# A change to a kernel

A Trainium2 kernel in raw Bass. Each change is traced through the code before it is run; then its result is given, and at the end why.

## The inputs

From the reference program:

~~~python
D_MODEL = 1024
BATCH = 1
SEQ = 512
DEPTH = 1
MEM_LEN = 256
D_MIX = D_MODEL
SSD_DIM = D_MIX // 2
SSD_HEAD_DIM = 64
SSD_HEADS = SSD_DIM // SSD_HEAD_DIM
SSD_GROUPS = 2
SSD_STATE = 64
CONV_K = 4
CHUNK = 128
SB_DIM = D_MIX - SSD_DIM
SB_HEAD_DIM = 64
SB_HEADS = SB_DIM // SB_HEAD_DIM
Q_BLOCK = 128
XA_HEADS = 4
XA_HEAD_DIM = 128
XA_DIM = XA_HEADS * XA_HEAD_DIM
D_FF = 4 * D_MODEL
EPS = 1e-5
GN = SSD_GROUPS * SSD_STATE
CONV_DIM = SSD_DIM + 2 * GN
IN_DIM = SSD_DIM + CONV_DIM + SSD_HEADS + 3 * SB_DIM
DEPTH_2 = 2
CHUNK_2 = 64
N_META = 16
N_MIXERS = 2
EPS_2 = 1e-6
GLA_HEADS = 4
GLA_KEY = D_MODEL // 2
GLA_DK = GLA_KEY // GLA_HEADS
GLA_DV = D_MODEL // GLA_HEADS
GLA_GATE_RANK = 16
GLA_TAU = 16.0
GLA_IN = 2 * GLA_KEY + 2 * D_MODEL
ATT_HEADS = 8
ATT_HEAD_DIM = D_MODEL // ATT_HEADS
KV_LATENT = 256
IDX_HEADS = 8
IDX_DIM = 64
TOPK_MAX = 256
DSA_IN = ATT_HEADS * ATT_HEAD_DIM + KV_LATENT + IDX_HEADS * IDX_DIM + IDX_DIM + IDX_HEADS
REL_BUCKETS = 32
def setup_inputs(seed=0):
    out = dict(first_inputs(seed))
    for name, value in second_inputs(seed + 1).items():
        if name != "x":
            out[name + "_2"] = value
    return out
def setup_inputs(seed=0):
    import zlib
    import numpy as np
    out = dict(_drawn_inputs(seed))
    spreads = {}
    factors = {'norm_xa_g': 8.0, 'norm_mem_g': 6.289, 'dsa_g_kv_2': 4.302}
    for name, (base, spread) in spreads.items():
        noise = np.random.default_rng([zlib.crc32(name.encode()), seed]).standard_normal(out[name].shape)
        drawn = base * np.exp(spread * noise) if base else spread * noise
        out[name] = __import__('jax').numpy.asarray(drawn.astype(out[name].dtype))
    for name, factor in factors.items():
        out[name] = (out[name] * factor).astype(out[name].dtype)
    return out
~~~

## The kernel

This version passes the check below. Parts that the changes do not touch are left out, as marked.

~~~python
from contextlib import ExitStack
import numpy as np
import concourse.bass as bass
from concourse import mybir
F32 = mybir.dt.float32
F32R = mybir.dt.float32r
ALU = mybir.AluOpType
ACT = mybir.ActivationFunctionType
AX = mybir.AxisListType
P = 128
D = 1024
KD = D // P
S1 = 512
META = 16
T2 = S1 + META
HALF = T2 // 2
# ... lines 17 to 21 left out
ATT_SCALE = 128.0 ** -0.5
# ... lines 23 to 25 left out
UNIT = 2048
# ... lines 27 to 29 left out
EPS1, EPS2 = 1e-5, 1e-6
LAYERS = [
# ... lines 32 to 37 left out
    ("ff1b", 8, 8, 2, S1, False), ("ff2b", 8, 16, 1, S1, False),
    ("a1", 1, 8, 1, T2, False), ("gq", 2, 8, 2, T2, False), ("gk", 2, 8, 5, T2, True),
# ... lines 40 to 49 stand in the diff
        self.name, self.units, self.kc, self.tpu, self.n, self.token_major = row
        self.unit0, self.tile0 = unit0, tile0
# ... lines 52 to 68 left out
def places(rows):
    out, at = {}, 0
# ... lines 71 to 76 left out
    half, exact = 16, 8
# ... lines 78 to 84 left out
def build(nc, weights, w_uk, w_uv, x_t, mem_t, meta_t, cols, consts, w_a2b, rel_t, rel_dram, out):
# ... lines 86 to 88 left out
    with ctx:
        def sb(name, shape, dt=F32, scope=ctx):
            return scope.enter_context(nc.sbuf_tensor(name, shape, dt))
# ... lines 92 to 94 left out
        def sem(name):
            if name not in sems:
                sems[name] = ctx.enter_context(nc.semaphore(name))
            return sems[name]
        h = sb("h", [P, KD, T2])
        x_hi = sb("x_hi", [P, KD, T2], F32R)
        x_lo = sb("x_lo", [P, KD, T2], F32R)
        w_raw = sb("w_raw", [P, 2, UNIT])
        w_hi = sb("w_hi", [P, 2, UNIT], F32R)
        w_lo = sb("w_lo", [P, 2, UNIT], F32R)
# ... lines 105 to 110 left out
        tmp = sb("tmp", [P, 4, T2])
        lin = [pb("lin0", [P, 2, 512]), pb("lin1", [P, 2, 512])]
        aux = pb("aux", [P, 4, 512])
        def const(name):
            return cst[:, CONSTS.index(name), :]
        def param(name, k=0, rows=P):
            return col[0:rows, col_at[name][0] + k:col_at[name][0] + k + 1]
        phase = ExitStack()
# ... lines 119 to 155 left out
        u_hi = sb("u_hi", [P, 16, T2], F32R, scope=phase)
        u_lo = sb("u_lo", [P, 16, T2], F32R, scope=phase)
# ... lines 158 to 166 left out
        g_phase = ExitStack()
        g_tok = sb("g_tok", [P, 5, S1], scope=g_phase)
# ... lines 169 to 190 stand in the diff
            name = f"{eng.engine.name}_chain"
            chains[name] = chains.get(name, 0) + 1
            ins.then_inc(sem(name), 1)
            eng.wait_ge(sem(name), chains[name])
        def half(ap):
            return ap.rearrange("p (x n) -> p x n", x=2)
        def psum_tile(slot, n):
            return lin[slot][:, :, 0:HALF] if n == T2 else lin[slot][:, 0, 0:n]
        def like_psum(ap, n):
            return half(ap) if n == T2 else ap
        def one(t, k, a, b):
            return t[:, bass.ds(k, 1), a:b].rearrange("p a n -> p (a n)")
        def wide(t, k, n):
            if n == T2:
                return t[:, bass.ds(k, 1), 0:n].rearrange("p a (x n) -> p (a x) n", x=2)
            return one(t, k, 0, n)
        def h_tile(k, n):
            return wide(h, k, n) if n == T2 else one(h, k, META, T2)
        def for_units(eng, L, body):
            if L.units >= 4 and L.units % 2 == 0 and not L.last:
                with eng.Fori(0, L.units // 2) as i:
                    body(0, i)
                    body(1, i)
            else:
                for u in range(L.units):
                    body(u % 2, u // 2)
        def split_hi(act, unit, i, tiles_before):
            s = unit % 2
            if not isinstance(tiles_before, int) or tiles_before:
# ... lines 220 to 239 stand in the diff
                if L.token_major:
                    width = UNIT // L.kc
                    starts = [0, META, META + P, META + 2 * P, META + 3 * P] if L.n == T2 else \
                        range(0, L.n, P)
                else:
                    width = P
                w = [t[:, s, :].rearrange("p (k n) -> p k n", k=L.kc) if L.kc != 6 else
                     t[:, s, 0:6 * 256].rearrange("p (k n) -> p k n", k=6) for t in (w_hi, w_lo)]
                for m in range(L.tpu):
                    slot, before, _ = L.tile(j, m, i)
                    if not isinstance(before, int) or before:
                        pe.wait_ge(sem(f"lin_taken{slot}"), before)
                    for half_n in range(2 if L.n == T2 and not L.token_major else 1):
                        for k in range(L.kc):
                            for p, (wp, xp_) in enumerate(((w[0], hi), (w[0], lo), (w[1], hi))):
                                if L.token_major:
                                    o = lin[slot][:, 0, 0:width]
                                    a, b = xp_[:, k, starts[m]:starts[m] + P], wp[:, k, 0:width]
                                else:
# ... lines 259 to 265 stand in the diff
            for_units(pe, L, unit)
        def act_evacuate(act, L, tile):
            def unit(j, i):
                next_hi(act, L, j, i)
                for m in range(L.tpu):
                    slot, _, n = L.tile(j, m, i)
                    act.wait_ge(sem("lin_done"), n + 1)
                    tile(j, i, m, slot).then_inc(sem(f"lin_taken{slot}"), 1)
# ... lines 274 to 281 stand in the diff
                for m in range(L.tpu):
# ... lines 283 to 285 left out
                    nc.vector.tensor_tensor(ht, ht, psum_tile(slot, L.n), ALU.add)\
                        .then_inc(sem(f"lin_taken{slot}"), 1)
# ... lines 288 to 292 left out
        class Norm:
            def __init__(self, name, k_tiles, n, eps, tiles, gain, hi=None, lo=None, full=None,
                         times=None, bank=0, after=None):
                self.name, self.k, self.n, self.eps = name, k_tiles, n, eps
                self.tiles, self.gain, self.hi, self.lo, self.full = tiles, gain, hi, lo, full
                self.times, self.bank, self.after = times, bank, after
                self.base = dict(norm_counts)
                for what in ("squares", "summed", "ready") + (("scaled", "hi") if full is None else ()):
                    norm_counts[what] += k_tiles
                norm_counts["root"] += 1
            def sem(self, what):
                return sem(f"norm_{what}")
            def wait(self, eng, what, n):
                eng.wait_ge(self.sem(what), self.base[what] + n)
            def sums(self):
                return aux[:, self.bank:self.bank + 2, 0:HALF] if self.n == T2 else \
                    aux[:, self.bank, 0:self.n]
        def pe_norm(pe, N):
            for k in range(N.k):
# ... lines 312 to 318 left out
                mm.then_inc(N.sem("summed"), 1)
# ... lines 320 to 335 left out
                        .then_inc(N.sem("hi"), 1)
        def dve_norm(dve, N):
# ... lines 338 to 343 left out
            for k in range(N.k):
                if N.full is not None:
                    nc.vector.scalar_tensor_tensor(N.full(k), N.tiles(k), N.gain(k), rstd[:, 0:N.n],
                                                   ALU.mult, ALU.mult).then_inc(N.sem("ready"), 1)
# ... lines 348 to 358 left out
                ins.then_inc(N.sem("scaled"), 1)
# ... lines 360 to 365 left out
        def h2(k):
            return h[:, k, :]
        def gains(name):
            return lambda k: param(name, k)
        def cols_of(t, n, first=0):
            return lambda k: t[:, first + k, 0:n]
# ... lines 372 to 383 left out
        for e in range(4):
            n_gla.append(Norm(f"n_gla{e}", 2, T2, EPS2, cols_of(go_t, T2, 2 * e),
                              lambda k, e=e: param("g_gla", 2 * e + k), cols_of(x_hi, T2, 2 * e),
                              cols_of(x_lo, T2, 2 * e), times=cols_of(r_t, T2, 2 * e), bank=2 * (e % 2),
                              after=n_gla[-1] if e else None))
# ... lines 389 to 396 stand in the diff
        def act_projections(act):
            act_evacuate(act, Z, lambda j, i, m, s: nc.scalar.activation(
                one(zs, 4 * i + 2 * j + m, 0, S1), psum_tile(s, S1), ACT.Silu))
# ... lines 400 to 403 left out
            raw, bias = lin[slot][0:8, 0, :], param("dt_bias", 0, 8)
            act.wait_ge(sem("lin_done"), n + 1)
            link(act, nc.scalar.activation(dt_row[:, 0, :], raw, ACT.Abs, bias=bias))
            nc.scalar.activation(dt_row[:, 2, :], raw, ACT.Relu, bias=bias)\
                .then_inc(sem(f"lin_taken{slot}"), 1)
# ... lines 409 to 423 left out
        def dve_projections(dve):
            dve_splits(dve, Z)
            for u in range(XBC.units):
                next_lo(dve, XBC, u % 2, u // 2)
                for m in range(2):
                    t = 2 * u + m
                    slot, before, _ = XBC.tile(u % 2, m, u // 2)
                    dve.wait_ge(sem(f"lin_taken{slot}"), before + 1)
# ... lines 432 to 469 left out
                    nc.tensor.transpose(aux[:, 1, t * P:t * P + P], conv_out[:, t, t0:t0 + P], const("ident"))
                nc.tensor.transpose(lin[1][:, 0, 0:P], conv_out[:, 4, t0:t0 + P], const("ident"))
# ... lines 472 to 561 left out
            def logits(hd, banks, only=None, stop=True):
                r, t = slice(64 * (hd % 2), 64 * (hd % 2) + 64), hd // 2
                for j in ((0, 1, 3, 2) if only is None else (only,)):
                    mm = nc.tensor.matmul(sb_bank(banks, j), k_t[r, t, P * j:P * j + P], q_t[r, t, P * j:S1],
                                          start=True, stop=stop)
                return mm
# ... lines 568 to 635 left out
            def logits(n):
                hd, t = n // 4, n % 4
                if n >= 2:
                    pe.wait_ge(sem("xa_exp"), n - 1)
                nc.tensor.matmul(aux[:, n % 2, 0:MEM], xq_t[:, hd, t * P:t * P + P], xk_t[:, hd, :],
                                 start=True, stop=True).then_inc(sem("xa_logits"), 1)
# ... lines 642 to 727 left out
        TOK = [(0, META)] + [(META + P * i, P) for i in range(4)]
# ... lines 729 to 807 left out
        def pe_gla(pe):
# ... lines 809 to 811 left out
            def new(c):
# ... lines 813 to 818 left out
                mm.then_inc(sem("gla_new"), 1)
            new(0)
            for c, (n, r0, rows) in enumerate(GCHUNK):
# ... lines 822 to 832 left out
                mm.then_inc(sem("gla_read"), 1)
        def act_gla(act):
            for c, (n, r0, rows) in enumerate(GCHUNK):
                t0 = TOK[n][0] + r0
                act.wait_ge(sem("gla_read"), c + 1)
                src = aux[:, 2 + c % 2, :].rearrange("p (f t) -> p f t", f=8)[:, :, 0:rows]
                nc.scalar.activation(go_t[:, :, t0:t0 + rows], src, ACT.Copy).then_inc(sem("gla_out"), 1)
        def dve_gla(dve):
            dve.wait_ge(sem("chunk_decay"), 1)
            for c in range(len(GCHUNK)):
# ... lines 843 to 845 left out
                for e in range(4):
                    s = gla_s[:, c % 2, e, :]
                    if c == 0:
                        ins = nc.vector.tensor_copy(s, gla_new(e))
                    else:
                        if e == 0:
                            dve.wait_ge(sem("gla_state"), 4 * c)
                        ins = nc.vector.scalar_tensor_tensor(
                            s, gla_s[:, (c - 1) % 2, e, :], chunk_decay[:, e, c:c + 1], gla_new(e),
                            ALU.mult, ALU.add)
                    ins.then_inc(sem("gla_state"), 1)
        def act_swiglu(act, L, name):
            def unit(j, i):
                next_hi(act, L, j, i)
# ... lines 860 to 869 stand in the diff
            def unit(j, i):
                next_lo(dve, L, j, i)
                t = 2 * i + j
                gate, before, _ = L.tile(j, 0, i)
# ... lines 874 to 884 stand in the diff
            for part in "ab":
                up = layer[f"up{n}{part}"]
                pe_linear(pe, up, x_hi, x_lo)
                wait_taken(pe, up)
# ... lines 889 to 894 left out
        def mlp_dve(dve, n):
            for part in "ab":
# ... lines 897 to 913 stand in the diff
            parts = ((0, HALF), (HALF, T2)) if n == 4 else ((0, KEYS[n]),)
            for x, (a, b) in enumerate(parts):
                for c in range(more):
                    o = banks[:, x, :] if n == 4 else banks
                    mm = nc.tensor.matmul(o, lhs(c), rhs(c, a, b), start=(c == 0), stop=(c == more - 1))
# ... lines 919 to 943 stand in the diff
                        act.wait_ge(sem("index_added"), step - 1)
                    b = step % 2
                    banks = lin[b][:, :, 0:HALF] if n == 4 else lin[b][:, 0, 0:KEYS[n]]
                    nc.scalar.activation(as_bank(tmp[:, b, 0:KEYS[n]], n), banks, ACT.Relu, scale=IDX_SCALE)\
                        .then_inc(sem("index_relu"), 1)
# ... lines 949 to 963 stand in the diff
                        dve.wait_ge(sem("index_added"), step)
                        ins = nc.vector.scalar_tensor_tensor(s, r, w, s, ALU.mult, ALU.add)
# ... lines 966 to 988 stand in the diff
            n_kv.wait(pe, "ready", 2)
            wait_taken(pe, AQ)
            for n, (t0, rows) in enumerate(BLOCK):
                for c in range(2):
                    at = (2 * n + c) * P
                    mm = nc.tensor.transpose(lin[at // 1024][0:rows, at % 1024 // 512, at % 512:at % 512 + P],
                                             c_t[:, c, t0:t0 + rows], const("ident"))
            mm.then_inc(sem("c_turned"), 1)
        def act_latent(act):
            act.wait_ge(sem("c_turned"), 1)
            for n, (t0, rows) in enumerate(BLOCK):
                at = 2 * n * P
                ins = nc.scalar.activation(c_tok[0:rows, n, :],
# ... lines 1002 to 1132 stand in the diff
                    return nc.scalar.activation(half(ki_t[:, :]), psum_tile(s, T2), ACT.Copy)
# ... lines 1134 to 1140 stand in the diff
            return weights[bass.ds(u, 1), :, :].rearrange("a p n -> (a p) n")
        block = ctx.enter_context(nc.Block())
        @block.sync
        def _(sp):
            sp.dma_start(h[:, :, META:T2], x_t).then_inc(sem("x_loaded"), 16)
            sp.dma_start(h[:, :, 0:META], meta_t).then_inc(sem("meta_loaded"), 16)
            sp.dma_start(cst[:, :, :], consts).then_inc(sem("consts_loaded"), 16)
            for s in range(2):
                sp.dma_start(w_raw[:, s, :], weights[s]).then_inc(sem(f"w_loaded{s}"), 16)
            with sp.Fori(1, n_units // 2) as i:
                for s in range(2):
                    sp.wait_ge(sem("w_lo_ready"), 2 * i + s - 1)
                    sp.dma_start(w_raw[:, s, :], one_unit(2 * i + s)).then_inc(sem(f"w_loaded{s}"), 16)
            if n_units % 2:
                sp.wait_ge(sem("w_lo_ready"), n_units - 2)
                sp.dma_start(w_raw[:, 0, :], weights[n_units - 1]).then_inc(sem("w_loaded0"), 16)
            n_fin2.wait(sp, "ready", 8)
            sp.dma_start(out, h[:, :, META:T2]).then_inc(sem("out_written"), 16)
            sp.wait_ge(sem("out_written"), 16)
        @block.scalar
        def _(act):
# ... lines 1162 to 1211 left out
            act.dma_start(wuk[:, :, :], w_uk).then_inc(sem("wuk_loaded"), 16)
            act.dma_start(wuv[:, :, :, :], w_uv).then_inc(sem("wuv_loaded"), 16)
            act_dsa_projections(act)
            act_index(act)
# ... lines 1216 to 1222 stand in the diff
            wait_taken(act, AOUT)
            act_norm(act, n_ffn1)
# ... lines 1225 to 1227 left out
        def _(pool):
            pool.dma_start(rel_row[:, :], rel_t).then_inc(sem("rel_loaded"), 16)
            pool.wait_ge(sem("rel_loaded"), 16)
            for s, e, b in bucket_runs()[0]:
                ins = nc.gpsimd.tensor_copy(rel_vec[:, s:e], rel_row[:, b:b + 1].broadcast_to([8, e - s]))
            ins.then_inc(sem("rel_spread"), 1)
            pool.wait_ge(sem("rel_spread"), 1)
            pool.dma_start(rel_dram, rel_vec[:, :].unsqueeze(1).broadcast_to([8, P, VEC]))\
# ... lines 1236 to 1244 stand in the diff
        def _(dve):
            nc.vector.memset(eps_t[:, 0:1], EPS1)
            nc.vector.memset(eps_t[:, 1:2], EPS2)
            nc.vector.memset(conv_in[:, :, 0:3], 0.0).then_inc(sem("started"), 1)
# ... lines 1249 to 1255 stand in the diff
            dve_stick(dve)
# ... lines 1257 to 1281 left out
            for L in (KW, QI, C_):
# ... lines 1283 to 1291 stand in the diff
            dve_norm(dve, n_fin2)
        @block.tensor
        def _(pe):
# ... lines 1295 to 1332 left out
            n_ffn0.wait(pe, "ready", 8)
# ... lines 1334 to 1345 stand in the diff
            pe_linear(pe, AOUT, x_hi, x_lo)
            pe_norm(pe, n_ffn1)
            n_ffn1.wait(pe, "ready", 8)
# ... lines 1349 to 1377 left out
        up, down = a["ffn_w_in_2"][n], a["ffn_w_out_2"][n]
# ... lines 1379 to 1384 left out
    kw = np.zeros((D, 256), ds.dtype)
# ... lines 1386 to 1440 left out
~~~

## The check

Each version is built for the chip and then run in the instruction-level simulator with its race detector on. The run must end, and the outputs must be finite and agree with the reference within bounds. A version can fail by a data race, a semaphore race, a deadlock, NaN or inf, wrong values, a read of memory that it has not written, or a refusal by the build. The simulator fills memory that was never written with NaN and refuses most reads of bytes that still belong to an earlier tile.

## Change 1, to the kernel above

~~~diff
--- before.py
+++ after.py
@@ -40,10 +40,10 @@
     ("gv", 4, 8, 5, T2, True), ("gr", 4, 8, 2, T2, False), ("g_out", 4, 8, 2, T2, False),
     ("up0a", 16, 8, 2, T2, False), ("dn0a", 8, 16, 1, T2, False),
     ("up0b", 6, 8, 2, T2, False), ("dn0b", 4, 6, 2, T2, False),
-    ("kw", 1, 8, 2, T2, False), ("qi", 2, 8, 2, T2, False), ("c", 1, 8, 2, T2, False),
-    ("aq", 4, 8, 2, T2, False), ("a_out", 4, 8, 2, T2, False),
-    ("up1a", 16, 8, 2, T2, False), ("dn1a", 8, 16, 1, T2, False),
-    ("up1b", 6, 8, 2, T2, False), ("dn1b", 4, 6, 2, T2, False),
+    ("kw", 1, 8, 2, T2, False), ("qi", 2, 8, 2, S1, False), ("c", 1, 8, 2, T2, False),
+    ("aq", 4, 8, 2, S1, False), ("a_out", 4, 8, 2, S1, False),
+    ("up1a", 16, 8, 2, S1, False), ("dn1a", 8, 16, 1, S1, False),
+    ("up1b", 6, 8, 2, S1, False), ("dn1b", 4, 6, 2, S1, False),
 ]
 class Linear:
     def __init__(self, row, unit0, tile0):
@@ -169,22 +169,25 @@
         g_phase.close()
         go_t = sb("go_t", [P, KD, T2], scope=phase)
         phase.close()
-        ki_t = sb("ki_t", [P, T2], scope=phase)
-        wi_row = sb("wi_row", [8, T2], scope=phase)
-        wi_tok = sb("wi_tok", [P, 5, 8], scope=phase)
-        qi_t = sb("qi_t", [P, 4, T2], scope=phase)
         c_t = sb("c_t", [P, 2, T2], scope=phase)
         c_tok = sb("c_tok", [P, 5, 256], scope=phase)
         scores = sb("scores", [P, 4, T2], scope=phase)
         best = sb("best", [P, 5, 8], scope=phase)
-        aq_t = sb("aq_t", [P, KD, T2], scope=phase)
+        aq_t = sb("aq_t", [P, KD, S1], scope=phase)
         rel_bias = sb("rel_bias", [P, 2, T2], scope=phase)
         wuk = sb("wuk", [P, 8, 256], scope=phase)
         wuv = sb("wuv", [P, 2, 8, P], scope=phase)
-        q_lat = sb("q_lat", [P, 2, T2], scope=phase)
-        u_t = sb("u_t", [P, 2, T2], scope=phase)
-        p_t = sb("p_t", [P, 1808], scope=phase)
-        at_stat = sb("at_stat", [P, 5, 4], scope=phase)
+        at_stat = sb("at_stat", [P, 4, 4], scope=phase)
+        index_phase = ExitStack()
+        ki_t = sb("ki_t", [P, T2], scope=index_phase)
+        wi_row = sb("wi_row", [8, T2], scope=index_phase)
+        wi_tok = sb("wi_tok", [P, 4, 8], scope=index_phase)
+        qi_t = sb("qi_t", [P, 4, S1], scope=index_phase)
+        index_phase.close()
+        q_lat = sb("q_lat", [P, 2, 2, S1], scope=phase)
+        u_t = sb("u_t", [P, 2, S1], scope=phase)
+        p_t = sb("p_t", [P, 2, 4, S1], scope=phase)
+        p_meta_t = sb("p_meta_t", [META, 2, S1], scope=phase)
         phase.close()
         chains = {}
         def link(eng, ins):
@@ -220,20 +223,20 @@
                 act.wait_ge(sem("lin_done"), tiles_before)
             act.wait_ge(sem(f"w_loaded{s}"), 16 * (unit // 2 + 1) + 16 * i)
             nc.scalar.activation(w_hi[:, s, :], w_raw[:, s, :], ACT.Copy).then_inc(sem("w_hi_ready"), 1)
-        def split_lo(dve, unit, i):
+        def split_lo(dve, unit, i, does):
             s = unit % 2
             dve.wait_ge(sem("w_hi_ready"), unit + 1 + 2 * i)
-            nc.vector.tensor_tensor(w_lo[:, s, :], w_raw[:, s, :], w_hi[:, s, :].bitcast(F32),
-                                    ALU.subtract).then_inc(sem("w_lo_ready"), 1)
+            does.tensor_tensor(w_lo[:, s, :], w_raw[:, s, :], w_hi[:, s, :].bitcast(F32),
+                               ALU.subtract).then_inc(sem("w_lo_ready"), 1)
         def next_hi(act, L, j, i):
             if L.last and 2 * i + j == L.units - 1:
                 return
             split_hi(act, L.unit0 + j + 1, i, L.tile(j, 0, i)[2])
-        def next_lo(dve, L, j, i):
+        def next_lo(dve, L, j, i, does=nc.vector):
             if L.last and 2 * i + j == L.units - 1:
                 return
-            split_lo(dve, L.unit0 + j + 1, i)
-        def pe_linear(pe, L, hi, lo):
+            split_lo(dve, L.unit0 + j + 1, i, does)
+        def pe_linear(pe, L, hi, lo, first=0):
             def unit(j, i):
                 s = (L.unit0 + j) % 2
                 pe.wait_ge(sem("w_lo_ready"), L.unit0 + j + 1 + 2 * i)
@@ -259,7 +262,7 @@
                                     n = HALF if L.n == T2 else L.n
                                     o = lin[slot][:, half_n, 0:n]
                                     a = wp[:, k, m * P:(m + 1) * P]
-                                    b = xp_[:, k, half_n * n:half_n * n + n]
+                                    b = xp_[:, k, first + half_n * n:first + half_n * n + n]
                                 last = nc.tensor.matmul(o, a, b, start=(k == 0 and p == 0),
                                                         stop=(k == L.kc - 1 and p == 2))
                     last.then_inc(sem("lin_done"), 1)
@@ -274,8 +277,8 @@
             for_units(act, L, unit)
         def act_splits(act, L):
             for_units(act, L, lambda j, i: next_hi(act, L, j, i))
-        def dve_splits(dve, L):
-            for_units(dve, L, lambda j, i: next_lo(dve, L, j, i))
+        def dve_splits(dve, L, does=nc.vector):
+            for_units(dve, L, lambda j, i: next_lo(dve, L, j, i, does))
         def dve_residual(dve, L):
             def unit(j, i):
                 next_lo(dve, L, j, i)
@@ -389,8 +392,8 @@
         n_ffn0 = Norm("n_ffn0", 8, T2, EPS2, h2, gains("g_ffn0"), cols_of(x_hi, T2), cols_of(x_lo, T2))
         n_mix1 = Norm("n_mix1", 8, T2, EPS2, h2, gains("g_mix1"), cols_of(x_hi, T2), cols_of(x_lo, T2))
         n_kv = Norm("n_kv", 2, T2, EPS2, cols_of(c_t, T2), gains("g_kv"), full=cols_of(c_t, T2))
-        n_ffn1 = Norm("n_ffn1", 8, T2, EPS2, h2, gains("g_ffn1"), cols_of(x_hi, T2), cols_of(x_lo, T2))
-        n_fin2 = Norm("n_fin2", 8, T2, EPS2, h2, gains("g_fin2"), full=h2)
+        n_ffn1 = Norm("n_ffn1", 8, S1, EPS2, h1, gains("g_ffn1"), cols_of(x_hi, S1), cols_of(x_lo, S1))
+        n_fin2 = Norm("n_fin2", 8, S1, EPS2, h1, gains("g_fin2"), full=h1)
         def eps_col(eps):
             return eps_t[:, 0:1] if eps == EPS1 else eps_t[:, 1:2]
         Z, XBC, DT, Q, K, V = (layer[n] for n in ("z", "xbc", "dt", "q", "k", "v"))
@@ -860,10 +863,10 @@
                 t = 2 * i + j
                 gate, _, n = L.tile(j, 0, i)
                 act.wait_ge(sem("lin_done"), n + 1)
-                nc.scalar.activation(half(tmp[:, j, :]), psum_tile(gate, T2), ACT.Silu)\
+                nc.scalar.activation(like_psum(tmp[:, j, 0:L.n], L.n), psum_tile(gate, L.n), ACT.Silu)\
                     .then_inc(sem(f"lin_taken{gate}"), 1)
                 act.wait_ge(sem(f"{name}_act"), t + 1)
-                nc.scalar.activation(one(u_hi, t, 0, T2), tmp[:, 2 + j, :], ACT.Copy)\
+                nc.scalar.activation(one(u_hi, t, 0, L.n), tmp[:, 2 + j, 0:L.n], ACT.Copy)\
                     .then_inc(sem(f"{name}_hi"), 1)
             for_units(act, L, unit)
         def dve_swiglu(dve, L, name):
@@ -874,11 +877,12 @@
                 up, up_before, n = L.tile(j, 1, i)
                 dve.wait_ge(sem(f"lin_taken{gate}"), before + 1)
                 dve.wait_ge(sem("lin_done"), n + 1)
-                nc.vector.tensor_tensor(half(tmp[:, 2 + j, :]), half(tmp[:, j, :]), psum_tile(up, T2), ALU.mult)\
+                nc.vector.tensor_tensor(like_psum(tmp[:, 2 + j, 0:L.n], L.n), like_psum(tmp[:, j, 0:L.n], L.n),
+                                        psum_tile(up, L.n), ALU.mult)\
                     .then_inc(sem(f"{name}_act"), 1)
                 dve.wait_ge(sem(f"{name}_hi"), t + 1)
-                nc.vector.tensor_tensor(one(u_lo, t, 0, T2), tmp[:, 2 + j, :], one(u_hi, t, 0, T2).bitcast(F32),
-                                        ALU.subtract).then_inc(sem(f"lin_taken{up}"), 1)
+                nc.vector.tensor_tensor(one(u_lo, t, 0, L.n), tmp[:, 2 + j, 0:L.n],
+                                        one(u_hi, t, 0, L.n).bitcast(F32), ALU.subtract).then_inc(sem(f"lin_taken{up}"), 1)
                 dve.wait_ge(sem(f"lin_taken{up}"), up_before + 1)
             for_units(dve, L, unit)
         def pe_swiglu(pe, n):
@@ -897,17 +901,19 @@
                 dve_swiglu(dve, layer[f"up{n}{part}"], f"up{n}{part}")
                 dve_residual(dve, layer[f"dn{n}{part}"])
         KW, QI, C_, AQ, AOUT = (layer[n] for n in ("kw", "qi", "c", "aq", "a_out"))
+        TILES = (1, 2, 3, 4)
         KEYS = [META + P * n for n in range(5)]
         BLOCK = [(0, META)] + [(META + P * i, P) for i in range(4)]
-        PT_AT = [0, T2, 2 * T2 - META, 3 * T2 - 2 * META - P, 4 * T2 - 3 * META - 3 * P]
         VEC = T2 + P - 1
         REL0 = T2 - P
+        def queries(n):
+            return slice((n - 1) * P, n * P)
         def scores_of(n):
             return scores[:, n - 1, 0:KEYS[n]]
         def bank_of(n):
             if n == 4:
                 return aux[:, 0:2, 0:HALF]
-            return aux[0:BLOCK[n][1], n % 2, 0:KEYS[n]]
+            return aux[:, (n - 1) % 2, 0:KEYS[n]]
         def as_bank(ap, n):
             return half(ap) if n == 4 else ap
         def pe_keys_times(pe, n, lhs, rhs, more, banks):
@@ -919,25 +925,25 @@
             return mm
         def pe_index(pe):
             wait_taken(pe, C_)
-            for n, (t0, rows) in enumerate(BLOCK):
-                mm = nc.tensor.transpose(aux[0:rows, 3, 8 * n:8 * n + 8], wi_row[0:8, t0:t0 + rows],
+            for n in TILES:
+                t0, rows = BLOCK[n]
+                mm = nc.tensor.transpose(aux[:, 3, 8 * n:8 * n + 8], wi_row[0:8, t0:t0 + rows],
                                          const("ident")[0:8, 0:8])
             mm.then_inc(sem("wi_turned"), 1)
             step = 0
-            for n in (1, 2, 3, 4):
-                t0 = BLOCK[n][0]
+            for n in TILES:
                 for hd in range(8):
                     r = slice(64 * (hd % 2), 64 * (hd % 2) + 64)
                     b = step % 2
                     if step >= 2:
                         pe.wait_ge(sem("index_relu"), step - 1)
                     banks = lin[b][:, :, 0:HALF] if n == 4 else lin[b][:, 0, 0:KEYS[n]]
-                    pe_keys_times(pe, n, lambda c: qi_t[r, hd // 2, t0:t0 + P],
+                    pe_keys_times(pe, n, lambda c: qi_t[r, hd // 2, queries(n)],
                                   lambda c, a, e: ki_t[r, a:e], 1, banks).then_inc(sem("index_dot"), 1)
                     step += 1
         def act_index(act):
             step = 0
-            for n in (1, 2, 3, 4):
+            for n in TILES:
                 for hd in range(8):
                     act.wait_ge(sem("index_dot"), step + 1)
                     if step >= 2:
@@ -949,15 +955,13 @@
                     step += 1
         def dve_index(dve):
             dve.wait_ge(sem("wi_turned"), 1)
-            for n, (t0, rows) in enumerate(BLOCK):
-                ins = nc.vector.tensor_copy(wi_tok[0:rows, n, :], aux[0:rows, 3, 8 * n:8 * n + 8])
-            link(dve, ins)
+            link(dve, nc.vector.tensor_copy(wi_tok[:, :, :], aux[:, 3, 8:40].rearrange("p (n e) -> p n e", n=4)))
             step = 0
-            for n in (1, 2, 3, 4):
+            for n in TILES:
                 s = scores_of(n)
                 for hd in range(8):
                     dve.wait_ge(sem("index_relu"), step + 1)
-                    r, w = tmp[:, step % 2, 0:KEYS[n]], wi_tok[:, n, hd:hd + 1]
+                    r, w = tmp[:, step % 2, 0:KEYS[n]], wi_tok[:, n - 1, hd:hd + 1]
                     if hd == 0:
                         ins = nc.vector.tensor_scalar(s, r, w, None, ALU.mult)
                     else:
@@ -966,23 +970,23 @@
                     ins.then_inc(sem("index_added"), 1)
                     step += 1
             dve.wait_ge(sem("index_added"), step)
-            for n in (1, 2, 3, 4):
+            for n in TILES:
                 ins = nc.vector.memset(scores[0:64, n - 1, KEYS[n] - 64:KEYS[n]], TAKEN)
             ins.then_inc(sem("top_round"), 1)
         def dve_topk(dve):
             with dve.Fori(0, TOPK // 8) as i:
                 dve.wait_ge(sem("top_round"), i + 1)
                 nc.vector.memset(best[:, 4, :], 0.0)
-                for n in (1, 2, 3, 4):
+                for n in TILES:
                     ins = nc.vector.max(best[:, n - 1, :], scores_of(n))
                 ins.then_inc(sem("top_best"), 1)
                 dve.wait_ge(sem("wi_turned"), 1)
                 dve.wait_ge(sem("top_best"), i + 1)
-                for n in (1, 2, 3, 4):
+                for n in TILES:
                     ins = nc.vector.match_replace(scores_of(n), best[:, n - 1, :], scores_of(n), TAKEN)
                 ins.then_inc(sem("top_round"), 1)
             dve.wait_ge(sem("top_round"), TOPK // 8 + 1)
-            for n in (1, 2, 3, 4):
+            for n in TILES:
                 link(dve, nc.vector.tensor_scalar(scores_of(n), scores_of(n), -3.3e38, NEG, ALU.is_gt, ALU.mult))
                 link(dve, nc.vector.memset(scores[0:64, n - 1, KEYS[n] - 64:KEYS[n]], NEG))
         def pe_latent(pe):
@@ -1002,131 +1006,171 @@
                                            lin[at // 1024][0:rows, at % 1024 // 512, at % 512:at % 512 + 256],
                                            ACT.Copy)
             ins.then_inc(sem("c_tok_ready"), 1)
+        HEADS = 8
         def pe_attend(pe):
             pe.wait_ge(sem("wuk_loaded"), 16)
             pe.wait_ge(sem("wuv_loaded"), 16)
             pe.wait_ge(sem("c_tok_ready"), 1)
+            def latent_q(hd):
+                if hd:
+                    pe.wait_ge(sem("at_q_ready"), hd)
+                for c in range(2):
+                    mm = nc.tensor.matmul(lin[0][:, c, :], wuk[:, hd, c * P:c * P + P], aq_t[:, hd, :],
+                                          start=True, stop=True)
+                mm.then_inc(sem("at_q"), 1)
+            def logits(hd, n):
+                m = 4 * hd + n - 1
+                if n == 1:
+                    pe.wait_ge(sem("at_q_ready"), hd + 1)
+                if n == 3:
+                    pe.wait_ge(sem("at_logits_read"), m - 1)
+                elif m and n != 2:
+                    pe.wait_ge(sem("at_logits_read"), m)
+                pe_keys_times(pe, n, lambda c: q_lat[:, hd % 2, c, queries(n)],
+                              lambda c, a, e: c_t[:, c, a:e], 2, bank_of(n)).then_inc(sem("at_logits"), 1)
             def turned(hd, n):
-                m = 5 * hd + n
+                m = 4 * hd + n - 1
                 pe.wait_ge(sem("at_p"), m + 1)
                 if m:
                     pe.wait_ge(sem("at_pt"), m)
+                if hd and n == 1:
+                    pe.wait_ge(sem("at_meta_pt"), hd)
                 for b in range(n + 1):
                     k0, kn = BLOCK[b]
-                    o = aux[0:kn, 3, 0:BLOCK[n][1]] if b == 0 else \
-                        aux[:, 2, (b - 1) * P:b * P]
-                    mm = nc.tensor.transpose(o, tmp[0:BLOCK[n][1], n % 2, k0:k0 + kn],
-                                             const("ident")[0:BLOCK[n][1], 0:BLOCK[n][1]])
+                    o = aux[0:kn, 3, queries(n)] if b == 0 else aux[:, 2, queries(b)]
+                    mm = nc.tensor.transpose(o, tmp[:, n - 1, k0:k0 + kn], const("ident"))
                 mm.then_inc(sem("at_turned"), 1)
-            for hd in range(8):
-                if hd:
-                    pe.wait_ge(sem("at_lo"), hd)
+            def mix(hd, c):
+                if c == 0:
+                    pe.wait_ge(sem("at_meta_pt"), hd + 1)
+                    if hd:
+                        pe.wait_ge(sem("at_lo"), hd)
+                o = lin[1][:, c, :]
+                mm = nc.tensor.matmul(o, c_tok[0:META, 0, c * P:c * P + P], p_meta_t[:, hd % 2, :],
+                                      start=True, stop=False)
+                for b in TILES:
+                    q0 = (b - 1) * P
+                    mm = nc.tensor.matmul(o[:, q0:S1], c_tok[:, b, c * P:c * P + P],
+                                          p_t[:, hd % 2, b - 1, q0:S1], start=False, stop=(b == 4))
+                if c == 1:
+                    mm.then_inc(sem("at_u"), 1)
+            def output(hd):
+                pe.wait_ge(sem("at_u_ready"), hd + 1)
                 for c in range(2):
-                    for x in range(2):
-                        mm = nc.tensor.matmul(lin[c][:, x, 0:HALF], wuk[:, hd, c * P:c * P + P],
-                                              aq_t[:, hd, x * HALF:x * HALF + HALF], start=True, stop=True)
-                mm.then_inc(sem("at_q"), 1)
-                pe.wait_ge(sem("at_q_ready"), hd + 1)
-                for n in range(5):
-                    t0, rows = BLOCK[n]
-                    m = 5 * hd + n
-                    if n == 4:
-                        pe.wait_ge(sem("at_logits_read"), m)
-                    elif m >= 2:
-                        pe.wait_ge(sem("at_logits_read"), m - 1 if n > 1 else m)
-                    pe_keys_times(pe, n, lambda c: q_lat[:, c, t0:t0 + rows],
-                                  lambda c, a, e: c_t[:, c, a:e], 2, bank_of(n)).then_inc(sem("at_logits"), 1)
-                    if n:
-                        turned(hd, n - 1)
-                turned(hd, 4)
-                pe.wait_ge(sem("at_pt"), 5 * hd + 5)
-                for c in range(2):
-                    for x in range(2):
-                        first = True
-                        for b in range(5):
-                            k0, kn = BLOCK[b]
-                            q0 = max(k0, x * HALF)
-                            if q0 >= (x + 1) * HALF:
-                                continue
-                            last_b = 4 if x else 2
-                            at = PT_AT[b] + q0 - k0
-                            mm = nc.tensor.matmul(lin[c][:, x, q0 - x * HALF:HALF], c_tok[0:kn, b, c * P:c * P + P],
-                                                  p_t[0:kn, at:at + (x + 1) * HALF - q0], start=first,
-                                                  stop=(b == last_b))
-                            first = False
-                mm.then_inc(sem("at_u"), 1)
-                pe.wait_ge(sem("at_u_ready"), hd + 1)
-                for x in range(2):
-                    for c in range(2):
-                        mm = nc.tensor.matmul(lin[0][:, x, 0:HALF], wuv[:, c, hd, :],
-                                              u_t[:, c, x * HALF:x * HALF + HALF], start=(c == 0), stop=(c == 1))
+                    mm = nc.tensor.matmul(lin[1][:, 0, :], wuv[:, c, hd, :], u_t[:, c, :],
+                                          start=(c == 0), stop=(c == 1))
                 mm.then_inc(sem("at_o"), 1)
+            latent_q(0)
+            for hd in range(HEADS + 1):
+                now, before = hd < HEADS, hd > 0
+                if now:
+                    logits(hd, 1)
+                    logits(hd, 2)
+                if before:
+                    mix(hd - 1, 0)
+                if now:
+                    turned(hd, 1)
+                    logits(hd, 3)
+                if before:
+                    mix(hd - 1, 1)
+                if now:
+                    turned(hd, 2)
+                    logits(hd, 4)
+                if hd + 1 < HEADS:
+                    latent_q(hd + 1)
+                if now:
+                    turned(hd, 3)
+                if before:
+                    output(hd - 1)
+                if now:
+                    turned(hd, 4)
         def act_attend(act):
             nc.scalar.preload_act_table(ACT.Exp)
-            def p_turned(hd, n):
-                m = 5 * hd + n
-                act.wait_ge(sem("at_turned"), m + 1)
-                rows, q0 = BLOCK[n][1], BLOCK[n][0]
-                for b in range(n + 1):
-                    k0, kn = BLOCK[b]
-                    src = aux[0:kn, 3, 0:rows] if b == 0 else aux[:, 2, (b - 1) * P:b * P]
-                    at = PT_AT[b] + q0 - k0
-                    x = nc.scalar.activation(p_t[0:kn, at:at + rows], src, ACT.Copy)
-                x.then_inc(sem("at_pt"), 1)
-            for hd in range(8):
+            def latent_q(hd):
                 act.wait_ge(sem("at_q"), hd + 1)
-                for c in range(2):
-                    x = nc.scalar.activation(half(q_lat[:, c, :]), lin[c][:, :, 0:HALF], ACT.Copy)
-                x.then_inc(sem("at_q_ready"), 1)
-                for n in range(5):
-                    m = 5 * hd + n
-                    rows = BLOCK[n][1]
-                    act.wait_ge(sem("at_max"), m + 1)
-                    t, st = tmp[0:rows, n % 2, 0:KEYS[n]], at_stat[0:rows, n, :]
-                    nc.scalar.activation(t, t, ACT.Exp, bias=st[:, 1:2], accum_out=st[:, 2:3])\
-                        .then_inc(sem("at_exp"), 1)
-                    if n:
-                        p_turned(hd, n - 1)
-                p_turned(hd, 4)
-                act.wait_ge(sem("at_u"), hd + 1)
-                for c in range(2):
-                    x = nc.scalar.activation(half(u_t[:, c, :]), lin[c][:, :, 0:HALF], ACT.Copy)
-                x.then_inc(sem("at_u_ready"), 1)
-                act.wait_ge(sem("at_o"), hd + 1)
-                nc.scalar.activation(half(x_hi[:, hd, :]), lin[0][:, :, 0:HALF], ACT.Copy).then_inc(sem("at_hi"), 1)
+                if hd >= 2:
+                    act.wait_ge(sem("at_logits"), 4 * (hd - 1))
+                nc.scalar.activation(q_lat[:, hd % 2, :, :], lin[0][:, :, :], ACT.Copy)\
+                    .then_inc(sem("at_q_ready"), 1)
+            def exp(hd, n):
+                act.wait_ge(sem("at_max"), 4 * hd + n)
+                t, st = tmp[:, n - 1, 0:KEYS[n]], at_stat[:, n - 1, :]
+                nc.scalar.activation(t, t, ACT.Exp, bias=st[:, 1:2], accum_out=st[:, 2:3])\
+                    .then_inc(sem("at_exp"), 1)
+            def turned(hd, n):
+                act.wait_ge(sem("at_turned"), 4 * hd + n)
+                if hd >= 2 and n == 1:
+                    act.wait_ge(sem("at_u"), hd - 1)
+                nc.scalar.activation(p_t[:, hd % 2, 0:n, queries(n)],
+                                     aux[:, 2, 0:n * P].rearrange("p (b q) -> p b q", b=n), ACT.Copy)\
+                    .then_inc(sem("at_pt"), 1)
+                if n == 4:
+                    act.wait_ge(sem("at_pt"), 4 * hd + 4)
+                    nc.scalar.activation(p_meta_t[:, hd % 2, :], aux[0:META, 3, :], ACT.Copy)\
+                        .then_inc(sem("at_meta_pt"), 1)
+            latent_q(0)
+            for hd in range(HEADS + 1):
+                now, before = hd < HEADS, hd > 0
+                if now:
+                    exp(hd, 1)
+                    exp(hd, 2)
+                    turned(hd, 1)
+                    exp(hd, 3)
+                if before:
+                    act.wait_ge(sem("at_u"), hd)
+                    if hd >= 2:
+                        act.wait_ge(sem("at_o"), hd - 1)
+                    nc.scalar.activation(u_t[:, :, :], lin[1][:, :, :], ACT.Copy).then_inc(sem("at_u_ready"), 1)
+                if now:
+                    turned(hd, 2)
+                if hd + 1 < HEADS:
+                    latent_q(hd + 1)
+                if now:
+                    exp(hd, 4)
+                    turned(hd, 3)
+                if before:
+                    act.wait_ge(sem("at_o"), hd)
+                    nc.scalar.activation(x_hi[:, hd - 1, 0:S1], lin[1][:, 0, :], ACT.Copy).then_inc(sem("at_hi"), 1)
+                if now:
+                    turned(hd, 4)
         def dve_attend(dve):
+            def biased(hd, n):
+                m = 4 * hd + n - 1
+                t, st = tmp[:, n - 1, 0:KEYS[n]], at_stat[:, n - 1, :]
+                dve.wait_ge(sem("at_logits"), m + 1)
+                if hd:
+                    dve.wait_ge(sem("at_turned"), m - 3)
+                at = REL0 - BLOCK[n][0]
+                nc.vector.scalar_tensor_tensor(as_bank(t, n), bank_of(n), ATT_SCALE,
+                                               as_bank(rel_bias[:, hd % 2, at:at + KEYS[n]], n),
+                                               ALU.mult, ALU.add).then_inc(sem("at_logits_read"), 1)
+                dve.wait_ge(sem("at_logits_read"), m + 1)
+                link(dve, nc.vector.tensor_tensor(t, t, scores_of(n), ALU.add))
+                link(dve, nc.vector.tensor_reduce(st[:, 0:1], t, AX.X, ALU.max))
+                nc.vector.tensor_scalar(st[:, 1:2], st[:, 0:1], -1.0, None, ALU.mult)\
+                    .then_inc(sem("at_max"), 1)
             def normalized(hd, n):
-                m, rows = 5 * hd + n, BLOCK[n][1]
-                t, st = tmp[0:rows, n % 2, 0:KEYS[n]], at_stat[0:rows, n, :]
+                m = 4 * hd + n - 1
+                t, st = tmp[:, n - 1, 0:KEYS[n]], at_stat[:, n - 1, :]
                 dve.wait_ge(sem("at_exp"), m + 1)
                 link(dve, nc.vector.reciprocal(st[:, 3:4], st[:, 2:3]))
                 nc.vector.tensor_scalar(t, t, st[:, 3:4], None, ALU.mult).then_inc(sem("at_p"), 1)
-            for hd in range(8):
-                dve.wait_ge(sem(f"bias_loaded{hd % 2}"), 16 * (hd // 2 + 1))
-                for n in range(5):
-                    m, (q0, rows) = 5 * hd + n, BLOCK[n]
-                    t, st = tmp[0:rows, n % 2, 0:KEYS[n]], at_stat[0:rows, n, :]
-                    dve.wait_ge(sem("at_logits"), m + 1)
-                    if n >= 2:
-                        dve.wait_ge(sem("at_turned"), m - 1)
-                    elif hd:
-                        dve.wait_ge(sem("at_turned"), 5 * hd)
-                    bias = rel_bias[0:rows, hd % 2, REL0 - q0:REL0 - q0 + KEYS[n]]
-                    ins = nc.vector.scalar_tensor_tensor(as_bank(t, n), bank_of(n), ATT_SCALE, as_bank(bias, n),
-                                                         ALU.mult, ALU.add)
-                    ins.then_inc(sem("at_logits_read"), 1)
-                    dve.wait_ge(sem("at_logits_read"), m + 1)
-                    if n:
-                        link(dve, nc.vector.tensor_tensor(t, t, scores_of(n), ALU.add))
-                    link(dve, nc.vector.tensor_reduce(st[:, 0:1], t, AX.X, ALU.max))
-                    nc.vector.tensor_scalar(st[:, 1:2], st[:, 0:1], -1.0, None, ALU.mult)\
-                        .then_inc(sem("at_max"), 1)
-                    if n:
-                        normalized(hd, n - 1)
-                normalized(hd, 4)
-                dve.wait_ge(sem("at_hi"), hd + 1)
-                nc.vector.tensor_tensor(half(x_lo[:, hd, :]), lin[0][:, :, 0:HALF],
-                                        half(x_hi[:, hd, :]).bitcast(F32), ALU.subtract).then_inc(sem("at_lo"), 1)
+            for hd in range(HEADS + 1):
+                if hd < HEADS:
+                    dve.wait_ge(sem(f"bias_loaded{hd % 2}"), 16 * (hd // 2 + 1))
+                    biased(hd, 1)
+                    biased(hd, 2)
+                    normalized(hd, 1)
+                    biased(hd, 3)
+                    normalized(hd, 2)
+                    normalized(hd, 3)
+                    biased(hd, 4)
+                    normalized(hd, 4)
+                if hd:
+                    dve.wait_ge(sem("at_hi"), hd)
+                    nc.vector.tensor_tensor(x_lo[:, hd - 1, 0:S1], lin[1][:, 0, :],
+                                            x_hi[:, hd - 1, 0:S1].bitcast(F32), ALU.subtract)\
+                        .then_inc(sem("at_lo"), 1)
         def act_dsa_projections(act):
             def kw_tile(j, i, m, s):
                 if m == 0:
@@ -1134,7 +1178,7 @@
                 return nc.scalar.activation(half(wi_row[:, :]), lin[s][0:8, :, 0:HALF], ACT.Copy, scale=W_IDX_SCALE)
             act_evacuate(act, KW, kw_tile)
             act_evacuate(act, QI, lambda j, i, m, s: nc.scalar.activation(
-                wide(qi_t, 4 * i + 2 * j + m, T2), psum_tile(s, T2), ACT.Copy))
+                qi_t[:, 4 * i + 2 * j + m, :], psum_tile(s, S1), ACT.Copy))
             act_evacuate(act, C_, lambda j, i, m, s: nc.scalar.activation(
                 half(c_t[:, m, :]), psum_tile(s, T2), ACT.Copy))
         def one_unit(u):
@@ -1216,7 +1260,7 @@
             act.wait_ge(sem("index_added"), 32)
             act_norm(act, n_kv)
             act_evacuate(act, AQ, lambda j, i, m, s: nc.scalar.activation(
-                wide(aq_t, 4 * i + 2 * j + m, T2), psum_tile(s, T2), ACT.Copy))
+                one(aq_t, 4 * i + 2 * j + m, 0, S1), psum_tile(s, S1), ACT.Copy))
             act_latent(act)
             act_attend(act)
             act_splits(act, AOUT)
@@ -1236,9 +1280,10 @@
                 .then_inc(sem("rel_kept"), 16)
             pool.wait_ge(sem("rel_kept"), 16)
             wait_taken(pool, layer["dn0b"])
+            dve_splits(pool, AQ, nc.gpsimd)
             for hd in range(8):
                 if hd >= 2:
-                    pool.wait_ge(sem("at_logits_read"), 5 * (hd - 1))
+                    pool.wait_ge(sem("at_logits_read"), 4 * (hd - 1))
                 shifted = bass.AP(tensor=rel_dram.tensor, offset=hd * P * VEC + P - 1, ap=[[VEC - 1, P], [1, T2]])
                 pool.dma_start(rel_bias[:, hd % 2, :], shifted).then_inc(sem(f"bias_loaded{hd % 2}"), 16)
         @block.vector
@@ -1249,7 +1294,7 @@
             dve.wait_ge(sem("cols_loaded"), 16)
             dve.wait_ge(sem("consts_loaded"), 16)
             dve_norm(dve, n_mix)
-            split_lo(dve, 0, 0)
+            split_lo(dve, 0, 0, nc.vector)
             dve_projections(dve)
             dve_ssd(dve)
             dve_norm(dve, n_ssd)
@@ -1283,9 +1328,9 @@
                 dve_splits(dve, L)
             dve_index(dve)
             dve_norm(dve, n_kv)
-            dve_splits(dve, AQ)
             dve_topk(dve)
             dve_attend(dve)
+            dve.wait_ge(sem(f"w_loaded{(AOUT.unit0 + 2) % 2}"), 16 * ((AOUT.unit0 + 2) // 2 + 1))
             dve_residual(dve, AOUT)
             dve_norm(dve, n_ffn1)
             mlp_dve(dve, 1)
@@ -1334,12 +1379,13 @@
             pe_swiglu(pe, 0)
             pe_norm(pe, n_mix1)
             n_mix1.wait(pe, "ready", 8)
-            for L in (KW, QI, C_):
-                pe_linear(pe, L, x_hi, x_lo)
+            pe_linear(pe, KW, x_hi, x_lo)
+            pe_linear(pe, QI, x_hi, x_lo, first=META)
+            pe_linear(pe, C_, x_hi, x_lo)
             pe_index(pe)
             pe_norm(pe, n_kv)
             pe.wait_ge(sem("index_relu"), 32)
-            pe_linear(pe, AQ, x_hi, x_lo)
+            pe_linear(pe, AQ, x_hi, x_lo, first=META)
             pe_latent(pe)
             pe_attend(pe)
             pe.wait_ge(sem("at_lo"), 8)
~~~

### Trace

1. Hunks in order.
 - LAYERS: qi, aq, a_out and the up1/dn1 rows go from T2=528 to S1=512 columns.
 - Buffers: ki_t, wi_row, wi_tok and qi_t move to index_phase, under q_lat, u_t, p_t and p_meta_t. q_lat and p_t gain two slots.
 - split_lo, next_lo, dve_splits: the issuing engine becomes an argument. pe_linear gains `first`.
 - n_ffn1, n_fin2: h1 at S1. Swiglu: widths from L.n.
 - Index: four tiles, aux bank 3 columns 8:40.
 - Attention: pipelined over heads on lin[0], lin[1], aux 0-3 and the at_* semaphores.
 - Pool: does AQ's low splits, so w_lo_ready has a second incrementer; bias loads wait on 4*(hd-1).
 - DVE: drops `dve_splits(dve, AQ)`, gains a w_loaded wait. PE: QI and AQ use first=META.

2. Widths. QI reads `xp_[:, k, first + half_n * n:...]` = columns 16:528 of x_hi, all written by n_mix1 at T2. qi_t is [P,4,512], and `queries(1..4)` cover 0:512. Old t0=16+128(n-1) minus META gives the same rows. AOUT uses first=0, matching `x_hi[:, hd - 1, 0:S1]`. Its residual uses `h_tile(k, S1)` = h columns 16:528, the columns `out` stores. The bodies of h1 and the norm helpers are left out; `sums` handles n=512 with one aux bank. Swiglu at 512 takes psum_tile = lin[slot][:,0,0:512], and at T2 like_psum still halves both sides. Shapes agree.

3. Space and overlay. New phase: c_t 4224, c_tok 5120, scores 8448, best 160, aq_t 16384, rel_bias 4224, wuk 8192, wuv 8192, at_stat 64, together 55008. The index set adds 2112+2112+128+8192=12544. The attention set adds 8192+4096+16384+4096=32768, reaching 87776. The old phase was 84048, so growth is 3728 bytes. With h, x_hi, x_lo, the w buffers and tmp (108288) that is 196064 of about 212992. The remaining persistent buffers are in lines left out, so the exact total cannot be formed.
 Can q_lat overwrite live index data? Its first write is ACT's latent_q(0), after ACT passed `act.wait_ge(sem("index_added"), 32)`. That is DVE's last wi_tok read; each index_added follows an index_relu, which follows index_dot, so PE's ki_t and qi_t reads are done too. wi_row was read before wi_turned, which DVE awaited. The overlay is ordered.

4. Two engines increment w_lo_ready. Let A=AQ.unit0, so AOUT.unit0=A+4. C_'s DVE split handles unit A and brings the count to A+1. Pool runs Fori of 2 trips over j=0,1, units A+1..A+4. Its first waits `w_hi_ready` ≥ A+2. Could Pool's increment overtake DVE's for A? ACT makes unit A+1's high part inside act_evacuate(AQ), after index_added 32. Those increments come from DVE instructions queued behind unit A's split, and the Trainium skill's TensorE page makes VectorE's queue strict FIFO. Pool's is later.
 At the other end DVE resumes with unit A+5. Its new wait is w_loaded for unit A+6 at 16*((A+6)//2+1). SP issues that load only after `w_lo_ready` ≥ A+5, which is Pool's last increment. The next load on that slot, A+8, needs w_lo_ready ≥ A+7, a later DVE split, so nothing else meets the wait. Increments form one chain.

5. Is the Pool instruction sound? w_raw, w_hi and w_lo are all in SBUF; the skill's GPSIMD page bars only PSUM and lists elementwise tensor_tensor as available. Each core handles its own 16 partitions and reads nothing Pool wrote. Writing slot (A+1)%2 of w_lo needs PE finished with unit A-1: ACT's split_hi waits lin_done at the tiles before AQ, and Pool waits for that ACT. w_raw reuse is held by SP's w_lo_ready wait. The F32R output is the type DVE wrote; the skill says nothing specific of F32R on this engine, a small residual.

6. Waits lost with DVE's AQ splits. DVE now reaches attention without observing AQ. It writes x_lo, which AQ matmuls read, only after at_hi; ACT raises at_hi after draining AQ's lin_done. tmp is covered by n_kv's norm and by at_logits behind AQ.

7. Index copy: transposes put n=1..4 at aux[:,3,8n:8n+8]; the copy takes 8:40 as four groups of 8 into wi_tok[:, n-1]. Reads of `wi_tok[:, n - 1, hd:hd + 1]` match.

8. Logit banks. n=1 uses aux 0, n=2 aux 1, n=3 aux 0, n=4 both. Head 0: n=1 and n=2 need no read wait, since PE passed n_kv ready 2; n=3 (m=2) waits reads ≥1; n=4 (m=3) waits ≥3. Head 3: n=1 (m=12) waits 12, covering n=4 of head 2 in both banks, so the unguarded n=2 behind it on PE is covered too. q_lat slot reuse: ACT waits `at_logits` ≥ 4(hd-1), all of head hd-2.

9. Transposes. turned(hd,n) waits at_p ≥ m+1 and at_pt ≥ m, so bank 2 is free. Bank 3 collects columns queries(1..4) and is read once at n=4; turned(hd+1,1) waits at_meta_pt ≥ hd+1. DVE rewrites tmp[:,n-1] after at_turned ≥ m-3 = 4(hd-1)+n, the matching tile of the prior head. ACT's p_t copy at n=1 for hd≥2 waits at_u ≥ hd-1, so mix(hd-2) has released the slot, p_meta_t included.

10. Mix. Its first matmul covers the full 512-column bank with start=True; later ones add at q0=0,128,256,384. Blocks p_t[:,s,b-1,q0:512] were filled by n≥b. It waits at_meta_pt ≥ hd+1, behind ACT's own at_pt ≥ 4hd+4 wait. lin[1] reuse: bank 0 by at_lo ≥ hd; bank 1 by output(hd-1)'s at_u_ready wait. output overwrites bank 0 only after ACT's u_t copy. DVE reads bank 0 after at_hi, so ACT and DVE never share it. lin[0] is gated by at_q_ready ≥ hd.

11. Could the pipeline lock? Head 0: logits 1,2; DVE biased 1,2; ACT exp 1,2; normalized 1; PE turned 1, logits 3; ACT turned 1, exp 3; normalized 2, PE turned 2, logits 4, latent_q(1); normalized 3, biased 4; ACT turned 2, q copy, exp 4; PE turned 3; normalized 4, PE and ACT turned 4. Head 1: mix(0,0) needs at_meta_pt 1, available; mix(0,1) precedes turned(1,2) on PE, and ACT's at_u 1 wait precedes its turned(1,2), so both advance. output(0) needs only that u copy; ACT raises at_hi, then DVE, after normalized(1,4), raises at_lo 1, needed only at mix(1,0). Trip 8 runs mix, output, x_hi and x_lo for head 7. Bias loads wait 4(hd-1), the last read of head hd-2. No cycle appears.

12. Statistics: at_max, at_exp and at_p each rise in order n=1..4 from one engine. st[:,0:2] is rewritten only after the prior head's exp was awaited in normalized; link covers DVE's read-backs.

13. Weighing: no fault emerged. The riskiest access is the low split moved to Pool on a semaphore DVE also raises; it closes through index_added 32 at entry and `dve.wait_ge(sem(f"w_loaded{(AOUT.unit0 + 2) % 2}"), ...)` at exit. Residual risk lies in the unseen space total and the Pool operand type. The forecast is a pass.

Verdict before the run: it passes the check (chance of passing: 80 in 100).

### Result

The version passed the check.

## Why change 1 passed

A near version failed with a semaphore race:

~~~text
SemaphoreRace: DVE (I-4398) increments semaphore 105:w_lo_ready from 116 to 117 and is not ordered after SP (I-10867)'s wait for it >= 116, which can be met by Pool (I-2207) (incremented it to 116) and also by this update: on hardware the wait may pass after either.
~~~

From that version to this one:

~~~diff
--- before.py
+++ after.py
@@ -1331,4 +1331,5 @@
             dve_topk(dve)
             dve_attend(dve)
+            dve.wait_ge(sem(f"w_loaded{(AOUT.unit0 + 2) % 2}"), 16 * ((AOUT.unit0 + 2) // 2 + 1))
             dve_residual(dve, AOUT)
             dve_norm(dve, n_ffn1)
~~~

The easiest place to break is the hand-over of `w_lo_ready`. The change lets Pool split AQ's weights while DVE goes on to `dve_topk` and `dve_attend`, so two engines raise one semaphore that SP counts.

With A = AQ's first unit, Pool handles units A+1 to A+4 and leaves the count at A+5. In the near version's message that is 116, so A is 111 and AOUT starts at unit 115. DVE's next split, unit 116, raises 116 to 117. It needs `w_hi_ready`, hence the load of unit 116, which SP issued after a wait for 115. Nothing printed places that split after SP's following wait for 116, which guards the load of unit 117, and the reported race means that it is not ordered after Pool's increment to 116 either. The message says exactly this: the wait can be met by Pool's increment and by DVE's.

The added `dve.wait_ge(sem(f"w_loaded{(AOUT.unit0 + 2) % 2}"), 16 * ((AOUT.unit0 + 2) // 2 + 1))` becomes `w_loaded1` at 944, the load of unit 117. SP issues it only after passing the wait for 116, so DVE's increment follows that wait. The rule here is that another engine's increment that the wait does not count must be ordered after the wait or after the increments that the wait counted; the message names the wait. Later increments are all DVE's.

The trace in hindsight. The forecast was right. Step 4 decided it: Pool's last increment brings A+5, SP's wait before loading A+6 is that same count, and the new `w_loaded` wait puts DVE behind it. That agrees with the message's 116 and 117.



At the entry, step 4 shows Pool's first increment after DVE's. It does not show it after SP's wait for A+1, and no printed line does; this is safe, because Pool's increment is ordered after the increments that the wait counted.

Step 3's total and step 6's words on `tmp` rest partly on left-out lines. The pass settles the space and the build's acceptance of the Pool operand type. It leaves the chip's handling of that operand open (not run).

To carry over. When part of a sequence of increments on one counted semaphore moves to another engine, check at each hand-over that the next engine's first increment is ordered, for every wait for the previous engine's last count, after that wait or after the increments that the wait counted, for example by waiting on something the waiter issues afterwards.
